# A change to a kernel

A Trainium2 kernel in raw Bass. Each change is traced through the code before it is run; then its result is given, and at the end why.

## The inputs

From the reference program:

~~~python
D_MODEL = 1024
BATCH = 1
SEQ = 512
DEPTH = 2
N_MEM = 256
NORM_EPS = 1e-6
ROPE_THETA = 500000.0
HEAD_DIM = 64
ROT_DIM = HEAD_DIM // 4
BLOCK = 128
LRU_WIDTH = D_MODEL
LRU_HEADS = 4
LRU_HEAD_DIM = LRU_WIDTH // LRU_HEADS
CONV_WIDTH = 4
LRU_C = 8.0
B_HEADS = 8
B_WIDTH = B_HEADS * HEAD_DIM
DILATED_PATTERN = ((128, 1), (512, 4), (2048, 16))
C_HEADS = 16
C_KV_HEADS = 2
C_WINDOW = 128
C_Q_WIDTH = C_HEADS * HEAD_DIM
C_KV_WIDTH = C_KV_HEADS * HEAD_DIM
C_QKV = C_Q_WIDTH + 2 * C_KV_WIDTH
XA_HEADS = 4
XA_HEAD_DIM = 128
XA_WIDTH = XA_HEADS * XA_HEAD_DIM
D_FF = -(-8 * D_MODEL // (3 * 256)) * 256
AB_IN = 2 * LRU_WIDTH + 3 * B_WIDTH
AB_SPLITS = (LRU_WIDTH, 2 * LRU_WIDTH, 2 * LRU_WIDTH + B_WIDTH, 2 * LRU_WIDTH + 2 * B_WIDTH)
AB_OUT = LRU_WIDTH + B_WIDTH
N_EVEN = (DEPTH + 1) // 2
N_ODD = DEPTH // 2
NEG = -1e30
kernel_name = "hybrid_rglru_dilated_swa_sink_block"
~~~

The reference program's inputs, by name, type and shape:

~~~text
x: float32 [1, 512, 1024]
mem: float32 [1, 256, 1024]
mix_norm: float32 [2, 1024]
ab_w_in: float32 [1, 1024, 3584]
lru_conv_w: float32 [1, 4, 1024]
lru_conv_b: float32 [1, 1024]
lru_wa: float32 [1, 4, 256, 256]
lru_ba: float32 [1, 4, 256]
lru_wx: float32 [1, 4, 256, 256]
lru_bx: float32 [1, 4, 256]
lru_lambda: float32 [1, 1024]
ab_w_out: float32 [1, 1536, 1024]
c_w_qkv: float32 [1, 1024, 1280]
c_b_qkv: float32 [1, 1280]
c_sinks: float32 [1, 16]
c_w_out: float32 [1, 1024, 1024]
c_b_out: float32 [1, 1024]
xa_norm: float32 [2, 1024]
xa_mem_norm: float32 [2, 1024]
xa_wq: float32 [2, 1024, 512]
xa_wkv: float32 [2, 1024, 1024]
xa_wo: float32 [2, 512, 1024]
ffn_norm: float32 [2, 1024]
ffn_w_gate_up: float32 [2, 1024, 5632]
ffn_w_down: float32 [2, 2816, 1024]
final_norm: float32 [1024]
~~~

## The kernel

This version passes the check below. Parts that the changes do not touch are left out, as marked.

~~~python
import concourse.bass as bass
from concourse import mybir
from contextlib import ExitStack
F32 = mybir.dt.float32
F32R = mybir.dt.float32r
ALU = mybir.AluOpType
ACT = mybir.ActivationFunctionType
AX = mybir.AxisListType
P = 128
T = 512
D = 1024
DB = D // P
# ... lines 13 to 18 left out
HD = 64
# ... lines 20 to 26 left out
SLOTS = 4
CHUNK = (12, 10)
# ... lines 29 to 65 left out
ROT = HD // 4
# ... lines 67 to 121 left out
def trunk(nc, x, mem, w_in, w_gates, w_out0, w_qkv, w_out1, xa_wq, xa_wkv, xa_wo, w_gate_up, w_down,
          vectors, gains, mask0, mask1, rope_cos, rope_sin, identity, out):
    ctx = ExitStack()
    with ctx:
# ... lines 126 to 144 left out
        w_hi = at("w_hi", [P, SLOTS, 2, 512], F32R, z_wh)
        w_lo = at("w_lo", [P, SLOTS, 2, 512], F32R, z_raw)
# ... lines 147 to 189 left out
        quad_v_lo = at("quad_v_lo", [P, 2, 4, 4, P], F32R, z_x)
        copied = {n: at(f"copied_{n}", [P, QHALF], F32, z_mv + 1024 * i) for i, n in enumerate(("c1", "c5", "u2", "u3"))}
        gain = at("gain", [P, D], F32, z_y + 8192)
        row_sq = at("row_sq", [P, 2 * TB, BANK], F32, z_zh)
        y_out = at("y_out", [P, TB, D], F32, z_zl)
        sq = at("sq", [P, 2, T], F32, z_const)
        acc = at("acc", [P, T], F32, z_const + 4096)
        rstd = at("rstd", [P, T], F32, z_const + 6144)
        ident = at("ident", [P, P], F32, z_const + 8192)
        ones_r = at("ones_r", [P, P], F32R, z_const + 8704)
        ones = ones_r[:].bitcast(F32)
        vec = at("vec", [P, NCOL], F32, z_const + 9216)
        z_small = z_const + 9216 + (4 * NCOL + 31) // 32 * 32
        small = at("small", [P, 8 * 8], F32, z_small)
        neg_sinks = at("neg_sinks", [P, C_HEADS], F32, z_small + 32)
        root = at("root", [P, 1], F32, z_small + 4640)
        stat = at("stat", [P, 3, 6, TB], F32, z_small + 256)
        cos_t = at("cos_t", [P, T], F32, z_small + 544)
        sin_t = at("sin_t", [P, T], F32, z_small + 2592)
        rms_tok = at("rms_tok", [P, 2 * TB], F32, z_small + 4672)
        stat0 = at("stat0", [P, 3, 5, 2 * TB], F32, z_small + 4704)
        mem_rstd = at("mem_rstd", [P, M], F32, z_small + 5184)
        rms_q = at("rms_q", [P, 2 * TB], F32, z_small + 6208)
        acc_hi, acc_lo = at("acc_hi", [P, T], F32R, z_const + 6144), at("acc_lo", [P, T], F32R, z_const + 4096)
        assert z_small + 6240 <= nc.sbuf_usable_end, (z_small + 6240, nc.sbuf_usable_end)
        ps = ctx.enter_context(nc.psum_tensor("ps", [P, 8, BANK], F32))
        flat = ps[:, :, :].rearrange("p b n -> p (b n)")
        def bank(group, m):
            return (group % 2) * 4 + m
        def quad_block(q, i, j, lo=False):
            return (quad_raw_lo if lo else quad_raw)[:, 2 * (q % 2) + i - 1, :, P * (j - 1):P * j]
        def kind_full(q, i):
            if i in (1, 2):
                return quad_block(q, i, 1)
            if i == 3:
                return quad_block(q, 2, 2)
            return quad_v[:, q % 2, {5: 0, 6: 1, 7: 2, 4: 3}[i]]
        def kind_lo(q, i):
            if i in (1, 2):
                return quad_block(q, i, 1, True)
            if i == 3:
                return quad_block(q, 2, 2, True)
            return quad_v_lo[:, q % 2, {5: 0, 6: 1, 7: 2, 4: 3}[i]]
        def kind_hi(i):
            return quad_hi[:, KIND_SLOT[i]]
        def runs():
            return [(l, c) for l in (0, 1) for c in (0, 1)]
        AFTER_RUN = {UNIT0[f"down{l}{c}"] + j: (QUAD0[l, c] + QUADS[c], j) for l, c in runs() for j in range(SLOTS)}
        def last_unit_done(eng, l, c):
            if c == 0:
                eng.wait_ge(s_ff, 4 * PLAIN * (l + 1))
            else:
                eng.wait_ge(s_done, TOLD[f"down{l}0"] + DB)
        def slot_left(eng, l, c, slot):
            if slot < SLOTS - 1:
                eng.wait_ge(s_used, UNIT0[f"down{l}{c}"] if slot == 2 else UNIT0[f"down{l}{c}"] - SLOTS + slot + 2)
            else:
                last_unit_done(eng, l, c)
        def sem(name):
            return ctx.enter_context(nc.semaphore(name))
        def v(name, m=0, n=1):
            return vec[:, COL[name] + m:COL[name] + m + n]
        s_ident, s_vec, s_rope, s_mask = [sem(n) for n in ("s_ident", "s_vec", "s_rope", "s_mask")]
        s_x = [sem(f"s_x_quarter{i}") for i in range(QUARTERS)]
        s_x1 = sem("s_x_second_tile")
        s_mem = sem("s_mem")
        s_raw = [sem(f"s_raw{i}") for i in range(SLOTS)]
        s_raw_first = [sem("s_first_raw_left"), sem("s_first_raw_right")]
        s_hi_first = sem("s_first_high_half")
        s_begun = sem("s_weight_begun")
        s_hi = sem("s_weight_hi")
        s_lo = sem("s_weight_lo")
        s_lo_first = sem("s_weight_lo_first_half")
        s_used = sem("s_weight_used")
        s_free = [sem("s_banks_free0"), sem("s_banks_free1")]
        s_done = sem("s_projected_tiles")
        s_ff = sem("s_ff_tiles")
        s_ff_gate, s_ff_silu, s_ff_up = sem("s_ff_gate"), sem("s_ff_silu"), sem("s_ff_up")
        s_ff_prod, s_ff_hi, s_ff_lo = sem("s_ff_prod"), sem("s_ff_hi"), sem("s_ff_lo")
        s_zs = sem("s_z_scaled")
        s_zqh, s_zql = sem("s_quad_z_hi"), sem("s_quad_z_lo")
        s_qraw = [sem(f"s_quad_raw{i}") for i in range(SLOTS)]
        s_v, s_wh, s_wl = sem("s_weight_sums"), sem("s_quad_weight_hi"), sem("s_quad_weight_lo")
        s_p, s_cp, s_c = sem("s_products"), sem("s_copied"), sem("s_quarters")
        s_q_silu, s_q_prod, s_q_hi = sem("s_quad_silu"), sem("s_quad_prod"), sem("s_quad_f_hi")
        s_h = sem("s_h")
        s_sq = sem("s_sq")
        s_acc = sem("s_acc")
        s_ach, s_acl = sem("s_acc_hi"), sem("s_acc_lo")
        s_zh = sem("s_z_hi")
        s_zl = sem("s_z_lo")
        s_sum = sem("s_sum")
        s_rms = sem("s_rms")
        s_diag = sem("s_token_rstd_diagonal")
        s_tok_sum, s_tok_rms, s_tok = sem("s_token_sum"), sem("s_token_rms"), sem("s_token_rstd")
        s_qk = sem("s_qk_scaled")
        s_rstd = sem("s_rstd")
        s_dve, s_act = sem("s_dve_chain"), sem("s_act_chain")
        s_const = sem("s_const")
        s_xp, s_c0, s_xc = sem("s_x_scaled"), sem("s_conv_first"), sem("s_conv")
        s_xch, s_xcl = sem("s_conv_hi"), sem("s_conv_lo")
        s_y_done, s_y, s_yg = sem("s_y_done"), sem("s_y_scaled"), sem("s_gelu")
        s_sp_e, s_sp = sem("s_exp_lambda"), sem("s_softplus")
        s_gate, s_gx = sem("s_gate_i"), sem("s_gated_input")
        s_at, s_lq, s_ls = sem("s_decay"), sem("s_one_minus_a2"), sem("s_input_scale")
        s_rec, s_rech, s_recl = sem("s_rec"), sem("s_rec_hi"), sem("s_rec_lo")
        s_v0 = sem("s_v0")
        s_qkv1, s_qkv1b, s_q1_done = sem("s_qkv1"), sem("s_qkv1_biased"), sem("s_q1_done")
        s_pack, s_spread = [sem(f"s_pack{i}") for i in range(3)], [sem(f"s_spread{i}") for i in range(3)]
        s_rot = sem("s_packs_rotated")
        s_v1p, s_v1 = sem("s_v1_turned"), sem("s_v1")
        s_ms = sem("s_mem_rms")
        s_mh, s_ml = sem("s_mem_hi"), sem("s_mem_lo")
        s_xh, s_xl = sem("s_cross_hi"), sem("s_cross_lo")
        s_pth = sem("s_prob_turned_hi")
        s_rows, s_fin_o = [sem("s_rows_left"), sem("s_rows_right")], [sem("s_final_left"), sem("s_final_right")]
        s_gained, s_mean = sem("s_left_gained"), sem("s_left_mean")
        s_out = sem("s_out")
        ATTN = {}
        xattn_sems = {"s_" + s: sem(f"s_xattn_{s}")
                      for s in ("scores", "max", "read", "exp", "rden", "prob", "turned", "pt", "head", "o_hi", "o_lo", "filler")}
        for name in ("xattn0", "xattn1"):
            a = dict(name=name, heads=XH, before=XH * int(name[-1]), **xattn_plan(), **xattn_sems)
            a["bank"] = lambda i, g=GROUP0[name]: (i + 4 * (g % 2)) % 8
            a["o_banks"] = [a["bank"](i) for i in (6, 7)]
            a["prob"] = [at(f"prob_{name}{i}", [P, a["width"]], F32, z_zh + 4 * a["width"] * i) for i in range(3)]
            z_turned = z_zh + 12 * a["width"]
            homes = [z_turned, z_turned + 8 * a["t_width"], z_x]
            a["prob_th"] = [at(f"prob_th_{name}{i}", [P, a["t_width"]], F32R, o) for i, o in enumerate(homes)]
            a["prob_tl"] = [at(f"prob_tl_{name}{i}", [P, a["t_width"]], F32R, o + 4 * a["t_width"]) for i, o in enumerate(homes)]
            assert z_turned + 16 * a["t_width"] <= z_raw
            ATTN[name] = a
        mx = dict(name="mixer", before=0, **mixer_plan())
        mx_bank = lambda i, g=GROUP0["mixer"]: (i + 4 * (g % 2)) % 8
        mx["s_banks"], mx["k_banks"] = [mx_bank(0), mx_bank(1)], [mx_bank(2), mx_bank(3)]
        mx["t_banks"], mx["o_banks"] = [mx_bank(4), mx_bank(5)], [mx_bank(6), mx_bank(7)]
        wide = 4 * mx["width"]
        early = [z_fh, z_fh + wide, z_fh + 2 * wide, z_fl]
        mx["prob"] = [at(f"prob_mixer{n}", [P, mx["width"]], F32, o)
                      for n, o in enumerate(early + early[:2] + [z_zh + 4 * wide, z_zh + 5 * wide])]
        early = [z_fl + wide, z_fl + 2 * wide]
        mx["prob_t"] = [at(f"prob_t_mixer{n}", [P, mx["width"]], F32, o)
                        for n, o in enumerate(early + early + [z_zh + wide * i for i in range(4)])]
        assert 3 * wide <= 4 * DB * T and z_zh + 6 * wide <= z_raw
        for s in ("scores", "max", "exp", "rden", "prob", "turned", "pt_dve", "pt_act", "head", "o_hi", "o_lo",
                  "filler", "filled"):
            mx["s_" + s] = sem(f"s_mixer_{s}")
        def wait_copied(eng, n, c):
            if c == 0:
                eng.wait_ge(mx["s_pt_dve"], n + 1)
            else:
                eng.wait_ge(mx["s_pt_act"], 2 * n + c)
        def turns_of(s):
            if 4 <= s < STEPS + 4:
                return [((s - 4) // 3, *divmod(k, 3)) for k in (2 * ((s - 4) % 3), 2 * ((s - 4) % 3) + 1)]
            return []
        def output_of(s):
            return (s - 7) // 3 if 7 <= s < STEPS + 7 and s % 3 == 1 else None
        wn = dict(name="window", before=0, **window_plan())
# ... lines 349 to 368 left out
        def loop(eng, count, body):
            if count == 1:
                body(0)
            elif count > 1:
                with eng.Fori(0, count) as i:
                    body(i)
        def free_needed(group):
            return 4 * (group // 2)
        block = ctx.enter_context(nc.Block())
        @block.sync
        def _(sp):
# ... lines 380 to 383 left out
            def unit(u, parts):
# ... lines 385 to 389 left out
                elif u_static >= SLOTS:
                    sp.wait_ge(s_used, u - SLOTS + 2)
                for lo, hi, src in parts:
                    sp.dma_start(raw[:, u_static % SLOTS, :, lo:hi], src).then_inc(s_raw[u_static % SLOTS], 32 // len(parts))
            def rows(w, r0, col, n=512):
                return w[r0:r0 + 2 * P, bass.ds(col, n)].rearrange("(a p) n -> p a n", p=P)
            def stream(name, w, units, col0=0, first=0, count=None, order=None):
                n = GROUPS[name] if count is None else count
                u0 = UNIT0[name] + first * units
                def body(i):
                    keep = seen[0]
                    for j in range(units):
                        unit(u0 + units * i + j, [(0, 512, rows(w, 2 * P * (order[j] if order else j), (first + i) * 512 + col0))])
                    seen[0] = keep + units
                if units % SLOTS == 0:
                    loop(sp, n, body)
                    seen[0] = u0 + n * units
# ... lines 407 to 409 left out
            def ff(l, c):
# ... lines 411 to 419 left out
                for n in range(QUADS[c]):
                    q = QUAD0[l, c] + n
                    col = f0 + 256 * (n // 2 + (0 if c else PLAIN)) + D_FF * (n % 2)
                    for half in range(2):
# ... lines 424 to 426 left out
                        elif half == 0:
# ... lines 428 to 434 left out
            def keys_rest():
                sp.wait_ge(s_qkv1b, 5)
                for e, r in enumerate((slice(0, HD - ROT), slice(HD + ROT, P))):
                    for half, to in enumerate((slice(0, HD - ROT), slice(HD + ROT, P))):
                        sp.dma_start(k1[to, e, :], k1_in[r, :]).then_inc(s_spread[0], 16)
            def keys_turned():
                sp.wait_ge(s_rot, 3)
                row = 32 * PACKS[0].index(DB)
                for e in range(2):
                    for to in (slice(HD - ROT, HD), slice(HD, HD + ROT)):
# ... lines 445 to 465 left out
            for i in range(Y_UNITS):
                if i == 0:
                    for t in range(4):
                        sp.wait_ge(s_qk, 4 + t + 1)
                        sp.dma_start(pack0[1][32 * t:32 * t + 32, :], k0[HD - ROT:HD + ROT, t, :]).then_inc(s_pack[1], 16)
                if i == 2:
                    sp.wait_ge(s_rot, 2)
                    for t in range(4):
                        sp.dma_start(k0[HD - ROT:HD + ROT, t, :], pack0[1][32 * t:32 * t + 32, :]).then_inc(s_spread[1], 16)
# ... lines 475 to 509 left out
            for t in range(TB):
                for half in range(2):
                    c = slice(half * BANK, (half + 1) * BANK)
                    if (t, half) == (TB - 1, 0):
                        continue
# ... lines 515 to 518 left out
        def _(pool):
            def normalise(a, n):
                pool.wait_ge(a["s_rden"], a["before"] + n + 1)
# ... lines 522 to 544 left out
            def high_part(u, slot, u_static=None):
                if u_static in AFTER_RUN:
                    quads, j = AFTER_RUN[u_static]
                    pool.wait_ge(s_p, DONE[quads - 1, (5, 2, 3, 4)[j]])
                pool.wait_ge(s_raw[slot], (u - slot + SLOTS) * (32 // SLOTS))
                pool.sem_inc(s_begun, 1)
                pool.tensor_scalar(w_hi[:, slot], raw[:, slot], 1.0, 1.0, ALU.mult, ALU.mult).then_inc(s_hi, 1)
            def high(u0, u1):
                while u0 < u1 and (u0 % SLOTS or u0 in AFTER_RUN):
                    high_part(u0, u0 % SLOTS, u0)
                    u0 += 1
                def body(i):
                    for j in range(SLOTS):
                        high_part(i * SLOTS + (u0 + j), j)
                loop(pool, (u1 - u0) // SLOTS, body)
                for u in range(u0 + (u1 - u0) // SLOTS * SLOTS, u1):
                    high_part(u, u % SLOTS)
            first = UNIT0["mixer"]
            for side in range(2):
                c = slice(256 * side, 256 * side + 256)
                pool.wait_ge(s_raw_first[side], 16)
                pool.sem_inc(s_begun, 1)
                pool.tensor_scalar(w_hi[:, 0, 0, c], raw[:, 0, 0, c], 1.0, 1.0, ALU.mult, ALU.mult).then_inc(s_hi_first, 1)
            pool.wait_ge(s_hi, FIRST_UNITS)
            high(FIRST_UNITS, first + 2)
            for s in range(STEPS + 2):
                if s % 3 == 0 and s:
                    normalise_pair(s // 3 - 1, first + s + 2)
                else:
                    high(first + s + 2, first + s + 3)
            at_unit = first + STEPS + 4
            for name in ("xattn0", "xattn1"):
                if name == "xattn1":
                    first = UNIT0["window"]
                    high(at_unit, first + 5)
                    normalise_window(0, 0)
                    high(first + 5, first + 6)
                    normalise_window(0, 1)
                    normalise_window(1, 0)
                    high(first + 6, first + 7)
                    normalise_window(1, 1)
                    high(first + 7, first + 8)
                    normalise_window(2, 0)
                    normalise_window(2, 1)
                    normalise_window(3, 0)
                    high(first + 8, first + 9)
                    normalise_window(3, 1)
                    normalise_window(4, 0)
                    normalise_window(4, 1)
                    normalise_window(5, 0)
                    normalise_window(5, 1)
                    high(first + 9, first + 10)
                    normalise_window(6, 0)
                    normalise_window(6, 1)
                    normalise_window(7, 0)
                    normalise_window(7, 1)
                    at_unit = first + 10
                first = UNIT0[name]
                high(at_unit, first + 4)
                for n in range(XH - 1):
                    normalise(ATTN[name], n)
                high(first + 4, first + 5)
                normalise(ATTN[name], XH - 1)
                high(first + 5, first + 8)
                at_unit = first + 8
                l = int(name[-1])
                for c in range(2):
                    high(at_unit, UNIT0[f"down{l}{c}"])
                    at_unit = UNIT0[f"down{l}{c}"]
            high(at_unit, UNITS)
        @block.tensor
        def _(pe):
            def product(o, half, kk, c0, c1, rhi, rlo, start, stop, unit_starts):
                whi, wlo = w_hi[:, half, kk, c0:c1], w_lo[:, half, kk, c0:c1]
                ins = pe.matmul(o, whi, rhi, start=start, stop=False)
                if unit_starts:
                    ins.then_inc(s_used, 1)
# ... lines 622 to 628 stand in the diff
                        (m, kk) for m in range(4) for kk in range(2)]
                    if j == 0:
                        if g_static >= 2:
# ... lines 632 to 637 stand in the diff
                            before(k)
                        if hook and (j, x_) == (hook_at or (min(2, units - 1), 4)):
                            hook()
                        if (j, x_) in hooks:
                            hooks[j, x_]()
                        hi, lo = rhs(k)
                        ins = product(ps[:, bank(g_static, m), 0:n], half, kk, P * m, P * (m + 1), hi, lo,
                                      k == 0, k == 2 * units - 1, x_ == 0 and not (attention_told and j == 0))
                        if j == units - 1 and kk == 1:
                            ins.then_inc(done, 1)
            def opening():
                for k in range(DB):
                    j, kk = divmod(k, 2)
                    zh, zl = z_hi[:, k, :], z_lo[:, k, :]
                    if k == DB - 1:
                        token_sums()
                    if k == 0:
                        pe.wait_ge(s_hi_first, 1)
                    else:
                        pe.wait_ge(s_hi, j + 1)
                    pe.wait_ge(s_zh, k + 1)
                    for m in range(4):
                        if k == 0 and m == 2:
                            pe.wait_ge(s_hi_first, 2)
                        ins = pe.matmul(ps[:, m, :], w_hi[:, j, kk, P * m:P * (m + 1)], zh, start=k == 0, stop=False)
                        if m == 0 and kk == 0:
                            ins.then_inc(s_used, 1)
                    if k == 0:
                        pe.wait_ge(s_lo_first, 1)
                    else:
                        pe.wait_ge(s_lo, j + 1)
                    for m in range(4):
                        pe.matmul(ps[:, m, :], w_lo[:, j, kk, P * m:P * (m + 1)], zh, start=False, stop=False)
                    pe.wait_ge(s_zl, k + 1)
                    for m in range(4):
                        ins = pe.matmul(ps[:, m, :], w_hi[:, j, kk, P * m:P * (m + 1)], zl, start=False, stop=k == DB - 1)
                        if k == DB - 1:
                            ins.then_inc(s_done, 1)
            def stage(name, units, rhs, done, ready=None, norm=None, first=0):
                g0, u0, ng = GROUP0[name], UNIT0[name], GROUPS[name]
                hook = (lambda: (memory_sum if norm == "mem" else norm_sum)(norm, g0 + 1)) if norm else None
                if norm == "mix0":
                    opening()
                    group(g0 + 1, g0 + 1, u0 + units, u0 + units, units, rhs, done, hooks={
                        (0, 1): token_rows, (0, 4): lambda: pe.wait_ge(s_tok_rms, 1),
                        (0, 6): lambda: pe.wait_ge(s_rms, NORM["mix0"] + 1)})
                    return
                group(g0, g0, u0, u0, units, rhs, done, before=ready, hook=hook, first=first, only=ng == 1,
                      hook_at={"mem": (3, 4), "ffn1": (2, 5)}.get(norm))
                if norm == "mem":
                    pe.wait_ge(s_ms, 8)
                elif norm and ng > 1:
                    pe.wait_ge(s_rms, NORM[norm] + 1)
                rest, at_g, at_u = ng - 1, g0 + 1, u0 + units
# ... lines 692 to 707 stand in the diff
                                       attention_told=told)
            def norm_sum(norm, g):
                if norm in SPLIT:
                    pe.wait_ge(s_acl, SPLIT[norm] + 1)
                else:
                    pe.wait_ge(s_acc, NORM[norm] + 1)
                pe.wait_ge(s_free[g % 2], free_needed(g))
                if norm[:2] == "xa":
                    for t in range(TB):
                        ins = pe.matmul(ps[:, bank(g, 3), t:t + 1], acc[:, t * P:(t + 1) * P], ones[:, 0:1],
                                        start=True, stop=True)
                    ins.then_inc(s_sum, 1)
                    return
                pe.matmul(ps[:, bank(g, 3), :], ones_r[:], acc_hi[:], start=True, stop=False)
                pe.matmul(ps[:, bank(g, 3), :], ones_r[:], acc_lo[:], start=False, stop=True).then_inc(s_sum, 1)
            g_sum = GROUP0["in_x"] + 1
            def token_sums():
                pe.wait_ge(s_acc, NORM["mix0"] + 1)
                for t in range(TB):
                    ins = pe.matmul(ps[:, bank(g_sum, 2), t:t + 1], acc[:, t * P:(t + 1) * P], ones[:, 0:1],
                                    start=True, stop=True)
                ins.then_inc(s_tok_sum, 1)
            def token_rows():
                pe.wait_ge(s_diag, TB)
                pe.matmul(ps[:, bank(g_sum, 3), :], ones[:], acc[:], start=True, stop=True).then_inc(s_sum, 1)
            def memory_sum(norm, g):
                pe.wait_ge(s_ms, 5)
                pe.wait_ge(s_free[g % 2], free_needed(g))
                pe.matmul(ps[:, bank(g, 2), 0:M], ones[:], mem_rstd[:], start=True, stop=True)
                for t in range(MB):
                    ins = pe.matmul(ps[:, bank(g, 3), t:t + 1], mem_rstd[:, t * P:(t + 1) * P], ones[:, 0:1],
                                    start=True, stop=True)
                ins.then_inc(s_ms, 1)
            def z(k):
                return z_hi[:, k, :], z_lo[:, k, :]
            def f(k):
                return f_hi[:, k, :], f_lo[:, k, :]
            def zf(k):
                return zf_hi[:, k, :], zf_lo[:, k, :]
            def quad_product(l, q, i, o, start):
                first_of_layer = q == QUAD0[l, 0]
                if first_of_layer:
                    pe.wait_ge(s_zql, 7 * l + Z_LOWS.index(i) + 1)
                pe.wait_ge(s_wl, LOW[q, i])
                for k in range(4):
                    whi, wlo = kind_hi(i)[:, k, :], kind_lo(q, i)[:, k, :]
                    zh, zl = zq_hi[:, i - 1, k, :], zq_lo[:, Z_SLOT[i], k, :]
                    pe.matmul(o, whi, zh, start=start and k == 0, stop=False, skip_group_check=True)
                    pe.matmul(o, whi, zl, start=False, stop=False, skip_group_check=True)
                    ins = pe.matmul(o, wlo, zh, start=False, stop=k == 3, skip_group_check=True)
                ins.then_inc(s_p, 1)
            def quads(l, c):
                g0, n_quads = GROUP0[f"quads{l}{c}"], QUADS[c]
                def home(n, i):
                    return ps[:, bank(g0 + n, i), 0:QHALF]
                def first_product(n):
                    pe.wait_ge(s_free[(g0 + n) % 2], free_needed(g0 + n))
                    quad_product(l, QUAD0[l, c] + n, 1, home(n, 0), True)
                first_product(0)
                for n in range(n_quads):
                    q = QUAD0[l, c] + n
                    a, b, d = home(n, 0), home(n, 1), home(n, 2)
                    quad_product(l, q, 5, d, True)
                    if n + 1 < n_quads:
                        quad_product(l, q, 2, b, True)
                        pe.wait_ge(s_cp, COPIED[q, "c1"])
                        quad_product(l, q, 6, a, False)
                        pe.wait_ge(s_cp, COPIED[q, "c5"])
                        quad_product(l, q, 3, d, False)
                        pe.wait_ge(s_cp, COPIED[q, "u2"])
                        quad_product(l, q, 7, a, False)
                        first_product(n + 1)
                    else:
                        pe.wait_ge(s_cp, COPIED[q, "c1"])
                        quad_product(l, q, 6, a, False)
# ... lines 783 to 791 left out
            def attention(a, l, fill, next_unit):
                g = GROUP0[a["name"]]
                pe.wait_ge(s_free[g % 2], free_needed(g))
                def scores(n):
# ... lines 796 to 798 left out
                    if n >= 2:
                        pe.wait_ge(a["s_read"], a["before"] + n - 1)
                    b0 = BANK * (a["bank"](0) + 2 * (n % 2))
                    for i, k0_, nk, c in a["scores"]:
# ... lines 803 to 806 left out
                        if n == 0 and i == 0:
                            ins.then_inc(s_used, 1)
# ... lines 809 to 811 left out
                def turns(n):
                    pe.wait_ge(a["s_prob"], a["before"] + n + 1)
                    if n >= 1:
                        pe.wait_ge(a["s_pt"], 2 * (a["before"] + n))
                    t0 = a["bank"](4) * BANK
                    for src, dst in a["turns"]:
                        ins = pe.transpose(flat[:, t0 + dst:t0 + dst + P], a["prob"][n % 3][:, src:src + P], ident[:])
                        if n == 2 and (src, dst) == a["turns"][0]:
                            ins.then_inc(s_used, 1)
                    ins.then_inc(a["s_turned"], 1)
                def values(n):
                    pe.wait_ge(a["s_pt"], 2 * (a["before"] + n + 1))
                    if n >= 2:
                        pe.wait_ge(a["s_o_lo"], a["before"] + n - 1)
                    for j, src, q0_, nq, start in a["values"]:
                        if n == 0:
                            pe.wait_ge(s_xl, 8 * l + 6 + j + 1)
                        o, c = ps[:, a["o_banks"][n % 2], q0_:q0_ + nq], slice(P * n, P * (n + 1))
# ... lines 830 to 852 left out
            def memory_keys(l, units, halves=(0, 1)):
                a, u0 = (mx, UNIT0["mixer"] + Y_UNITS) if l == 0 else (wn, UNIT0["window"] + Q_UNITS)
                for j in units:
# ... lines 856 to 858 left out
                    for m in [2 * e + i for e in halves for i in range(2)]:
                        o = ps[:, a["k_banks"][m // 2], (m % 2) * M:(m % 2 + 1) * M]
                        for kk in range(2):
                            k = 2 * j + kk
                            mh, ml = mem_hi[l][:, k, :], mem_lo[l][:, k, :]
                            whi, wlo = w_hi[:, half, kk, P * m:P * (m + 1)], w_lo[:, half, kk, P * m:P * (m + 1)]
                            ins = pe.matmul(o, whi, mh, start=k == 0 and m % 2 == 0, stop=False, skip_group_check=True)
                            if m == 0 and kk == 0:
                                ins.then_inc(s_used, 1)
# ... lines 868 to 871 left out
            def memory_values(l, j, tiles=range(MB)):
# ... lines 873 to 876 left out
                for t in tiles:
                    o = ps[:, a["o_banks"][t], :]
                    for kk in range(2):
                        k = 2 * j + kk
                        mh, ml = mem_h[:, k, t * P:(t + 1) * P], mem_l[:, k, t * P:(t + 1) * P]
                        ins = pe.matmul(o, mh, w_hi[:, half, kk, :], start=k == 0, stop=False)
                        if j and t == 0 and kk == 0:
                            ins.then_inc(s_used, 1)
                        pe.matmul(o, mh, w_lo[:, half, kk, :], start=False, stop=False)
                        ins = pe.matmul(o, ml, w_hi[:, half, kk, :], start=False, stop=k == DB - 1)
# ... lines 887 to 895 left out
            for hd in range(LRU_HEADS):
                g, u0 = GROUP0["gates"] + hd, UNIT0["gates"] + hd
                group(g, g, u0, u0, 1, lambda k: f(2 * hd + k), s_done,
                      before=lambda k: pe.wait_ge(s_xcl, 2 * hd + k + 1))
            stage("in_k", 4, z, s_done)
            def values_by_token():
                g, u0 = GROUP0["in_v"], UNIT0["in_v"]
                pe.wait_ge(s_free[g % 2], free_needed(g))
                for j in range(4):
                    pe.wait_ge(s_lo, u0 + j + 1)
                    slot = (u0 + j) % SLOTS
                    for t in range(TB):
                        o = ps[:, bank(g, t), :]
                        for kk in range(2):
                            k = 2 * j + kk
                            zh, zl = z_hi[:, k, t * P:(t + 1) * P], z_lo[:, k, t * P:(t + 1) * P]
                            ins = pe.matmul(o, zh, w_hi[:, slot, kk, :], start=k == 0, stop=False)
                            if t == 0 and kk == 0:
                                ins.then_inc(s_used, 1)
                            pe.matmul(o, zh, w_lo[:, slot, kk, :], start=False, stop=False)
                            ins = pe.matmul(o, zl, w_hi[:, slot, kk, :], start=False, stop=k == DB - 1)
# ... lines 917 to 919 left out
            def mixer_scores(s):
# ... lines 921 to 926 left out
                for i in mx["chunks"][c]:
                    c0 = mx["start"][i] - mx["base"][c]
                    for e in range(2):
                        r = slice(HD * e, HD * e + HD)
# ... lines 931 to 935 left out
            def mixer_turns(p, e, c):
# ... lines 937 to 945 left out
                for x_, (i, j, src) in enumerate(mx["blocks"][c]):
                    ins = pe.transpose(ps[:, mx["t_banks"][k % 2], P * x_:P * (x_ + 1)], mx["prob"][n][:, src:src + P],
                                       ident[:])
                ins.then_inc(mx["s_turned"], 1)
            def mixer_values(p):
# ... lines 951 to 955 left out
                for x_, (i, j, src) in enumerate(blocks):
                    for e in range(2):
                        n = 2 * p + e
                        ins = pe.matmul(ps[HD * e:HD * e + HD, mx["o_banks"][p % 2], P * i:P * (i + 1)],
                                        v0[:, j, HD * n:HD * n + HD], mx["prob_t"][n][:, src:src + P], start=x_ == 0,
                                        stop=x_ == len(blocks) - 1)
                ins.then_inc(mx["s_head"], 1)
            def half_columns(a, u0, i, done, s_taken, taken, tiles=(0, 1)):
                u, t, j = u0 + i, i // 2, i % 2
                pe.wait_ge(s_lo, u + 1)
                for m in tiles:
# ... lines 967 to 972 left out
                    if j:
                        ins.then_inc(done, 1)
# ... lines 975 to 983 left out
            out0_unit = ahead(*out0, told=False)
            pe.wait_ge(s_free[GROUP0["mixer"] % 2], free_needed(GROUP0["mixer"]))
            for s in range(STEPS + 5):
# ... lines 987 to 994 left out
                elif s < STEPS:
# ... lines 996 to 1001 left out
            for l in (0, 1):
                if l:
# ... lines 1004 to 1018 left out
                    def window_scores(p, c):
# ... lines 1020 to 1022 left out
                        x_ = 2 * p + c
                        if x_:
                            pe.wait_ge(wn["s_max"], 2 * x_)
                        for i in wn["chunks"][c]:
                            c0 = wn["start"][i] - wn["base"][c]
                            for e in range(2):
                                r = slice(HD * e, HD * e + HD)
# ... lines 1030 to 1034 left out
                    def window_turns(p, e, c):
# ... lines 1036 to 1043 left out
                        for x_, (i, j, src) in enumerate(wn["blocks"][c]):
                            ins = pe.transpose(ps[:, wn["t_banks"][c], P * x_:P * (x_ + 1)], wn["prob"][n][:, src:src + P],
                                               ident[:])
                        ins.then_inc(wn["s_turned"], 1)
                    def window_values(p):
# ... lines 1049 to 1053 left out
                        for x_, (i, j, src) in enumerate(blocks):
                            for e in range(2):
                                n = 2 * p + e
                                ins = pe.matmul(ps[HD * e:HD * e + HD, wn["o_banks"][p % 2], P * i:P * (i + 1)],
                                                v1[:, j, HD * (p // 4):HD * (p // 4) + HD], wn["prob_t"][n][:, src:src + P],
                                                start=x_ == 0, stop=x_ == len(blocks) - 1)
# ... lines 1060 to 1073 left out
                    out1_unit = ahead(*out1, told=False)
# ... lines 1075 to 1154 left out
                xo = (f"xo{l}", 2, f, s_done, lambda k: pe.wait_ge(ax["s_o_lo"], ax["before"] + k + 1))
# ... lines 1156 to 1171 left out
            def rows_of_unit(half, j, t):
# ... lines 1173 to 1175 left out
                for kk in range(2):
                    k = 2 * j + kk
# ... lines 1178 to 1180 left out
                    whi, wlo = w_hi[:, u % SLOTS, kk, :], w_lo[:, u % SLOTS, kk, :]
                    ins = pe.matmul(o, fh, whi, start=False, stop=False, skip_group_check=True)
                    if t == 0 and kk == 0:
                        ins.then_inc(s_used, 1)
# ... lines 1185 to 1200 left out
        def _(dve):
            chain = Chain(dve, s_dve)
            link = chain.link
            told = [0]
            def low_part(u, u_static):
                slot = u_static % SLOTS
                dve.wait_ge(s_hi, u + 1)
                dve.tensor_tensor(w_lo[:, slot], raw[:, slot], w_hi[:, slot].bitcast(F32), ALU.subtract).then_inc(s_lo, 1)
            def low_to(u1):
                for u in range(told[0], min(u1, UNITS)):
                    low_part(u, u)
                told[0] = max(told[0], min(u1, UNITS))
            def first_low(half):
                dve.wait_ge((s_hi_first, s_hi)[half], (2, 1)[half])
                dve.tensor_tensor(w_lo[:, 0, half], raw[:, 0, half], w_hi[:, 0, half].bitcast(F32),
                                  ALU.subtract).then_inc((s_lo_first, s_lo)[half], 1)
            def residual(norm, done, bias=None, group0=0, norm_next=True, units=(), between=None):
                turn = split_turns(*units) if done else {}
                to_hi, to_lo = (zf_hi, zf_lo) if norm[:3] == "ffn" else (z_hi, z_lo)
                def low(m):
# ... lines 1221 to 1225 left out
                    elif m:
# ... lines 1227 to 1237 left out
                if done:
                    low_to(turn[-1])
                for m in range(DB if done else 0):
                    dve.wait_ge(s_done, TOLD[done] + m + 1)
# ... lines 1242 to 1252 left out
                    low_to(min(turn.get(m, 0), UNITS if norm_next else units[1]))
                    if between and m == 3:
                        between()
                if norm_next:
                    for m in range(DB - 1 if done else 0, DB):
                        low(m)
                        if not done:
# ... lines 1260 to 1262 left out
                    if not done:
# ... lines 1264 to 1268 left out
                if done and norm_next:
# ... lines 1270 to 1283 left out
            def rotate(rows, tmp, tiles):
                r = slice(0, 32 * tiles)
# ... lines 1286 to 1323 left out
            def output(a, tile, k):
                dve.wait_ge(a["s_o_hi"], a["before"] + tile + 1)
                dve.tensor_tensor(f_lo[:, k, :], ps[:, a["o_banks"][tile % 2], :], f_hi[:, k, :].bitcast(F32),
                                  ALU.subtract).then_inc(a["s_o_lo"], 1)
            def attention(a, l):
                u0 = UNIT0[a["name"]]
                def maxima(n):
                    st = stat[:, n % 3]
                    dve.wait_ge(a["s_scores"], a["before"] + n + 1)
# ... lines 1333 to 1337 left out
                def denominator(n):
                    st = stat[:, n % 3]
                    dve.wait_ge(a["s_exp"], a["before"] + n + 1)
                    dve.reciprocal(st[:, 4, 0:TB], st[:, 2, 0:TB]).then_inc(a["s_rden"], 1)
                def turned(n):
                    if n >= 3:
                        dve.wait_ge(a["s_head"], a["before"] + n - 2)
                    for half in range(2):
                        dve.wait_ge(s_pth, 2 * XH * l + 2 * n + half + 1)
                        c, t0 = slice(BANK * half, BANK * (half + 1)), (a["bank"](4) + half) * BANK
# ... lines 1348 to 1378 left out
                dve.wait_ge(a["s_o_lo"], a["before"] + XH)
# ... lines 1380 to 1389 left out
            told[0] = 1
# ... lines 1391 to 1429 left out
            def qk_scaled(x_, name):
                for t in range(4):
                    scaled(x_[:, t, :], GROUP0[name], t, TOLD[name] + t + 1)
# ... lines 1433 to 1486 left out
            def mixer_maxima(s):
# ... lines 1488 to 1490 left out
                for e in range(2):
                    dve.wait_ge(mx["s_scores"], 2 * s + e + 1)
                    for i in mx["chunks"][c]:
                        s0, w, c0 = mx["start"][i], P * (i + 1), mx["start"][i] - mx["base"][c]
                        ins = dve.tensor_tensor_reduce(mx["prob"][2 * p + e][:, s0:s0 + w],
                                                       ps[:, mx["s_banks"][e], c0:c0 + w], m0[:, TB * P - w:TB * P],
                                                       -HD ** -0.5, -NEG, ALU.add, ALU.min,
# ... lines 1498 to 1561 left out
            residual("xa0", "out0", group0=GROUP0["out0"], units=(UNIT0["out0"] + 6, UNIT0["xq0"]))
            for l in (0, 1):
                if l:
                    one_over_rms("mix1")
                    wn_unit = UNIT0["window"]
                    def qkv1(dst, group, m, free=1):
                        scaled(dst, GROUP0[group], m, TOLD[group] + m + 1, free)
# ... lines 1569 to 1576 left out
                    def window_maxima(p, c):
# ... lines 1578 to 1580 left out
                        for e in range(2):
                            n = 2 * p + e
                            dve.wait_ge(wn["s_scores"], 2 * (2 * p + c) + e + 1)
                            for i in wn["chunks"][c]:
                                s0, w, c0 = wn["start"][i], wn["wide"][i], wn["start"][i] - wn["base"][c]
                                ins = dve.tensor_tensor_reduce(wn["prob"][n][:, s0:s0 + w],
                                                               ps[:, wn["s_banks"][e], c0:c0 + w], m1[:, 2 * P - w:2 * P],
                                                               -HD ** -0.5, neg_sinks[:, n:n + 1], ALU.add, ALU.min,
# ... lines 1589 to 1688 left out
                    residual("xa1", "out1", bias="b_out", group0=GROUP0["out1"],
                             units=(UNIT0["out1"] + 4, UNIT0["xq1"]))
                one_over_rms(f"xa{l}")
                attention(ATTN[f"xattn{l}"], l)
                residual(f"ffn{l}", f"xo{l}", group0=GROUP0[f"xo{l}"],
                         units=(UNIT0[f"xo{l}"] + 2, UNIT0[f"up{l}0"]))
# ... lines 1695 to 1738 left out
                def weight_sum(q, i):
# ... lines 1740 to 1744 left out
                    elif i == 2:
# ... lines 1746 to 1748 left out
                    elif i == 3:
# ... lines 1750 to 1768 left out
                def quads(c, rest, later):
# ... lines 1770 to 1792 left out
                    for n in range(n_quads):
# ... lines 1794 to 1801 left out
                        if n == 0:
                            rest()
# ... lines 1804 to 1884 left out
                residual("mix1", f"down{l}0", group0=GROUP0[f"down{l}0"], norm_next=False,
                         units=(down0 + CHUNK[0] // 2, down0 + CHUNK[0]), between=lambda: quad_begin(QUAD0[l, 1]))
                quads(1, lambda: None, lambda: None)
                down0 = UNIT0[f"down{l}1"]
                if l == 0:
                    residual("mix1", "down01", group0=GROUP0["down01"], units=(down0 + CHUNK[1] // 2, down0 + CHUNK[1]))
# ... lines 1891 to 1906 left out
        def _(act):
            def weight_high(u):
                act.wait_ge(s_raw[u % SLOTS], 32 * (u // SLOTS + 1))
                if u == 0:
                    act.activation(w_hi[:, 0, 1], raw[:, 0, 1], ACT.Copy).then_inc(s_hi, 1)
                else:
                    act.activation(w_hi[:, u % SLOTS], raw[:, u % SLOTS], ACT.Copy).then_inc(s_hi, 1)
            def residual(norm):
# ... lines 1915 to 1923 left out
                for m in range(DB):
# ... lines 1925 to 1935 left out
                    elif m:
# ... lines 1937 to 1978 left out
            def output(a, tile, k):
                act.wait_ge(a["s_head"], a["before"] + tile + 1)
                act.activation(f_hi[:, k, :], ps[:, a["o_banks"][tile % 2], :], ACT.Copy).then_inc(a["s_o_hi"], 1)
            def attention(a, l):
                def exps(n):
                    st = stat[:, n % 3]
                    act.wait_ge(a["s_max"], a["before"] + n + 1)
                    if n >= 3:
                        act.wait_ge(a["s_turned"], a["before"] + n - 2)
# ... lines 1988 to 1992 left out
                    act.wait_ge(a["s_exp"], a["before"] + n + 1)
                    act.nop().then_inc(a["s_read"], 1)
                def turned(n):
                    act.wait_ge(a["s_turned"], a["before"] + n + 1)
                    if n >= 3:
                        act.wait_ge(a["s_head"], a["before"] + n - 2)
# ... lines 1999 to 2051 left out
            def qk_gathered(i, x_):
                for t in range(4):
                    act.wait_ge(s_qk, 4 * i + t + 1)
                    act.dma_start(pack0[i][32 * t:32 * t + 32, :], x_[HD - ROT:HD + ROT, t, :]).then_inc(s_pack[i], 16)
            def qk_spread(i, x_):
                act.wait_ge(s_rot, i + 1)
                for t in range(4):
                    act.dma_start(x_[HD - ROT:HD + ROT, t, :], pack0[i][32 * t:32 * t + 32, :]).then_inc(s_spread[i], 16)
# ... lines 2060 to 2133 left out
            for l in (0, 1):
                if l:
                    def bias(t, n, x_):
                        act.wait_ge(s_qkv1, n)
                        act.activation(x_, x_, ACT.Identity, bias=v("b_qkv", t)).then_inc(s_qkv1b, 1)
# ... lines 2139 to 2141 left out
                    def gather(t, biased):
# ... lines 2143 to 2145 left out
                        act.dma_start(pack[g % 2][row:row + 32, :], tile[HD - ROT:HD + ROT, :]).then_inc(s_pack[g], 16)
                    def spread(g):
                        act.wait_ge(s_rot, 2 + g + 1)
                        for t in PACKS[g]:
                            row = slot(t)[1]
                            if t < DB:
                                act.dma_start(q1[HD - ROT:HD + ROT, t, :], pack[g % 2][row:row + 32, :]).then_inc(s_spread[g], 16)
# ... lines 2153 to 2269 left out
                def quads(c, rest, later):
# ... lines 2271 to 2290 left out
                    for n in range(n_quads):
# ... lines 2292 to 2302 left out
                        if n == 0:
                            rest()
# ... lines 2305 to 2364 left out
def tables():
# ... lines 2366 to 2378 left out
    rot = HD // 4
# ... lines 2380 to 2383 left out
    root_hd = np.float32(HD ** 0.5)
    return dict(mask0=mask0 * root_hd, mask1=mask1 * root_hd, rope_cos=cos16.astype(np.float32),
                rope_sin=sin16.astype(np.float32), identity=np.eye(P, dtype=np.float32))
def kernel(**inputs):
# ... lines 2388 to 2393 left out
    side = np.concatenate([np.arange(ROT, HD), np.arange(ROT), np.arange(HD, P)])
# ... lines 2395 to 2417 left out
~~~

## The check

Each version is built for the chip and then run in the instruction-level simulator with its race detector on. The run must end, and the outputs must be finite and agree with the reference within bounds. A version can fail by a data race, a semaphore race, a deadlock, NaN or inf, wrong values, a read of memory that it has not written, or a refusal by the build. The simulator fills memory that was never written with NaN and refuses most reads of bytes that still belong to an earlier tile.

## Change 1, to the kernel above

~~~diff
--- before.py
+++ after.py
@@ -622,7 +622,7 @@
                 pe.matmul(o, whi, rlo, start=False, stop=False)
                 return pe.matmul(o, wlo, rhi, start=False, stop=stop)
             def group(g_static, g, u0_static, u0, units, rhs, done, n=T, before=None, hook=None, first=0, last=None,
-                      attention_told=False, only=False, hook_at=None, hooks={}):
+                      attention_told=False, only=False, hook_at=None, hooks={}, split=False):
                 for j in range(first, units if last is None else last):
                     rows_first = before and not (only and j == units - 1)
                     order = [(m, kk) for kk in range(2) for m in range(4)] if rows_first else [
@@ -632,6 +632,24 @@
                             pe.wait_ge(s_free[g_static % 2], 4 * (g_static // 2) + (g - g_static) * 2)
                     pe.wait_ge(s_lo, u0 + j + 1)
                     half = (u0_static + j) % SLOTS
+                    if split and not hook and not hooks and not before:
+                        for x_ in range(4):
+                            for kk in range(2):
+                                k = 2 * j + kk
+                                hi, lo = rhs(k)
+                                for y_ in range(3):
+                                    for e in range(2):
+                                        m = (x_ + 2 * (1 - e)) % 4
+                                        r = slice(HD * e, HD * e + HD)
+                                        w = (w_lo if y_ == 2 else w_hi)[r, half, kk, P * m:P * (m + 1)]
+                                        ins = pe.matmul(ps[:, bank(g_static, m), 0:n], w, (lo if y_ == 1 else hi)[r],
+                                                        start=k == 0 and y_ == 0 and x_ < 2,
+                                                        stop=k == 2 * units - 1 and y_ == 2 and x_ >= 2)
+                                        if x_ == kk == y_ == e == 0 and not (attention_told and j == 0):
+                                            ins.then_inc(s_used, 1)
+                                        if j == units - 1 and kk == 1 and y_ == 2 and (x_ == 3 or (x_ == 2 and e == 0)):
+                                            ins.then_inc(done, 1 + e)
+                        continue
                     for x_, (m, kk) in enumerate(order):
                         k = 2 * j + kk
                         if before and m == 0:
@@ -692,16 +710,16 @@
                 def body(i):
                     for s in range(2):
                         group(at_g + s, at_g + s + 2 * i, at_u + units * s, at_u + units * s + 2 * units * i,
-                              units, rhs, done)
+                              units, rhs, done, split=True)
                 if 2 * units % SLOTS == 0:
                     if rest // 2:
                         loop(pe, rest // 2, body)
                     if rest % 2:
                         group(at_g + rest - 1, at_g + rest - 1, at_u + units * (rest - 1),
-                              at_u + units * (rest - 1), units, rhs, done)
+                              at_u + units * (rest - 1), units, rhs, done, split=True)
                 else:
                     for s in range(rest):
-                        group(at_g + s, at_g + s, at_u + units * s, at_u + units * s, units, rhs, done)
+                        group(at_g + s, at_g + s, at_u + units * s, at_u + units * s, units, rhs, done, split=True)
             def ahead(name, units, rhs, done, ready, told=True):
                 g0, u0 = GROUP0[name], UNIT0[name]
                 return lambda j: group(g0, g0, u0, u0, units, rhs, done, before=ready, first=j, last=j + 1,
~~~

### Trace

1. The hunks, in order.
   - `group` gains the parameter `split=False`. No memory is touched.
   - A new branch in `group` handles a unit when `split and not hook and not hooks and not before`. It replaces the 24 full-depth matmuls of a unit with 48 half-depth ones. It reads `w_hi`, `w_lo` and the rhs pair in partitions 0-63 or 64-127, writes the group's four banks, and increments `s_used` and `done`.
   - `stage` passes `split=True` in `body`, the odd remainder and the unrolled remainder. `ahead`, the gates calls and the first group of a stage keep the old path.

2. Which calls take the branch? The `rest` groups pass neither `before` nor `hook`, and `hooks` keeps its default `{}`, so they do. The `mix0` call passes `hooks` and no `split`. Groups run with `ready` go through `before=ready`, so they stay on the old path. A rest group follows the first group, which already waited for every k of the rhs. No wait goes missing: the branch sits after `pe.wait_ge(s_free...)` at j = 0 and after `pe.wait_ge(s_lo, u0 + j + 1)`. The DVE raises `s_lo` only after waiting on `s_hi`, so both weight halves are present.

3. The bank pattern, from `m = (x_ + 2 * (1 - e)) % 4`.
   - x_=0: e0 gives m=2, e1 gives m=0.
   - x_=1: e0 gives m=3, e1 gives m=1.
   - x_=2: e0 gives m=0, e1 gives m=2.
   - x_=3: e0 gives m=1, e1 gives m=3.

   Every bank gets both halves of the contraction exactly once per (kk, y_). The three y_ terms are hi·hi, hi·lo and lo·hi, the same as `product`. The sum is therefore the old one in another order.

4. Start flags. With j=0, kk=0, y_=0, `start` is true for x_=0 (banks 2 and 0) and x_=1 (banks 3 and 1). Each is the first write of its bank, with 128 output partitions and 512 columns, so the whole region is cleared and overwritten. At x_=2, bank 0 is written by e0 without `start` and accumulates onto e1's half. At kk=1, k is 1 and `start` is false. No bank is cleared twice. At the last unit, `stop` falls at kk=1, y_=2, x_>=2: banks 0, 2, 1, 3, each at its last write. Nothing reopens a group.

5. Do row tiles collide in a bank? The Trainium skill's PSUM page warns that two row tiles must not write one bank × quadrant at the same time, and that software must prevent it. Adjacent e0/e1 matmuls are in banks 2/0, 3/1, 0/2, 1/3: always different. The nearest change of row tile on one bank is bank 0: e1 ends x_=0 there and e0 begins at x_=2, with the 12 matmuls of x_=1 between. For bank 2, e0's last at x_=0 and e1's first at x_=2 have more. Across units, e1 on bank 3 ends x_=3; the next unit's x_=0 uses banks 2 and 0, and e0 reaches bank 3 only at x_=1, again 12 later. The TensorE page states that matmuls start and end in program order, so twelve 512-column matmuls lie between. No overlap follows; what remains is a checker that would demand an explicit wait between row tiles, which no printed line shows.

6. `done` counts. At the last j, kk=1, y_=2: x_=2 e0 adds 1 (bank 0 finished), x_=2 e1 adds nothing, x_=3 e0 adds 1 (bank 1 finished), x_=3 e1 adds 2. The total is 4, as before.
   - A wait for +1 needs bank 0: its e1 half ended at x_=0 and its e0 half is the signalling instruction.
   - +2 needs bank 1, in the same manner.
   - +3 is met by the jump from 2 to 4, by which time bank 2, ended at x_=2 e1, precedes it on the queue and on the same row tile.
   - +4 is bank 3 itself.

   Had x_=2 e1 signalled, a wait for bank 1 would pass early; the condition `(x_ == 3 or (x_ == 2 and e == 0))` prevents that.

7. Can a reader hit a bank being written? After the first increment a consumer reads bank 0 while PE goes on with banks 2, 1 and 3. After the second, bank 1 is read while e1 finishes bank 3. The following group uses the other four banks, behind `s_free`. Separate banks close this.

8. An increment of 2 on a matmul is new. The Trainium skill's overview lists compute semaphores as incremented by 1 and DMA semaphores by 16. `then_inc` takes an amount, and DMAs here already pass 16 and others; no printed line refuses 2 on an engine instruction. This is an open risk, small but real. As for semaphore races, all these increments come from one in-order queue and the waits are `wait_ge`, so the jump creates no second way to meet a wait.

9. `s_used`. The chain `x_ == kk == y_ == e == 0` holds once per unit, on the first of 48. Its completion is meant to say that the previous unit's reads are over. The previous unit's last matmul is e1 in rows 64-127, and the first one now is e0 in rows 0-63: could the later finish first? The TensorE page reports concurrent row-tiled matmuls completing in exact issue order, and says one increment on the last tile is sound. So with units 4-7, `s_used` for unit 5 does imply unit 4's slot is free, and `sp.wait_ge(s_used, u - SLOTS + 2)` keeps its meaning. No `attention_told` is passed by `stage`, so no count is lost.

10. Operand legality. `w_hi[r, half, kk, P*m:P*(m+1)]` is [64, 128] starting at partition 0 or 64, and `(hi)[r]` is [64, 512] at the same start: legal row tiles, the output starting at partition 0. dtypes remain F32R on both sides. The mixer code already uses `r = slice(HD * e, HD * e + HD)`, though the dtype of those operands is left out. The Trainium skill does not say that F32R refuses 64 rows. `z_hi[:, k, :]` is an access pattern, and slicing one again occurs in `kind_hi(i)[:, k, :]`.

11. Loops and progress. In `body`, `half` and `bank` use static values with s = 0, 1; for two-unit stages 2·units is 4 and slots repeat, as guarded by `2 * units % SLOTS == 0`. The rhs depends on k only. Bank 0's signal comes later than before, but still in the last unit, where the group waits for nothing after `s_lo`, so no cycle forms. Rhs buffers are rewritten only after full counts, carried by the group's last matmul.

12. Weighing. No certain fault was found. The riskiest access is the second row tile's accumulation into a bank the other row tile wrote, closed by the two-apart rotation in `m = (x_ + 2 * (1 - e)) % 4` with in-order matmuls. Next come an objection to unsynchronised row tiles (B) and to the increment of 2 or F32R half-rows (H). The forecast is a pass.

Verdict before the run: it passes the check (chance of passing: 73 in 100).

### Result

The version failed with a data race.

~~~text
PsumBankConflict: PSUM bank conflict (core 0): PE WRITE(ps) and the earlier PE WRITE(ps) both use PSUM bank 0, partitions 0-31, and nothing orders them: the earlier instruction is PE instruction #1229 and engine PE is only synchronized with PE instructions through #1169. PSUM collision: two Tensor Engine matmuls from different row tiles (stationary operands at SBUF partitions 64 and 0, tiling mode 64x128) write the same PSUM bank quadrant (partitions 0-127 and 0-127) without ordering. The PE array runs different row tiles of one tiling mode concurrently; on trn2 this is NRT error 1004 (PSUM_COLLISION) at 4 or more fp32 columns per matmul and silently wrong sums at 1-2 columns.
Prior Instruction I-2801 :  PE Matmult out=[dt.float32@ps_set:[[4096, 128], [1, 512]]] in=[dt.float32r@f_hi_55_set+397824:[[6144, 64], [1, 512]], dt.float32r@w_lo_54_set+264704:[[4096, 64], [1, 128]]] start_tensor_calc=False stop_tensor_calc=False tile_size=(64, 128) tile_position=(64, 0) 
Current Instruction I-2814 :  PE Matmult out=[dt.float32@ps_set:[[4096, 128], [1, 512]]] in=[dt.float32r@f_hi_55_set+4096:[[6144, 64], [1, 512]], dt.float32r@w_hi_53_set+2048:[[4096, 64], [1, 128]]] start_tensor_calc=False stop_tensor_calc=False tile_size=(64, 128) tile_position=(0, 0) 
~~~

## Trying a fix

The earlier write, PE #1229, has `w_lo[64:128]` at slot 2, kk=1, m=0: e=1 at x_=0. The current one has `w_hi[0:64]`, kk=0, m=0: e=0 at x_=2. The 12 matmuls of x_=1 lie between, but PE is synchronized only through #1169. Step 5 took queue order for ordering, yet row tiles run concurrently. The line `m = (x_ + 2 * (1 - e)) % 4` swaps the row tile of banks 0 and 2 at x_=2 and of banks 1 and 3 at x_=3, and swaps back at the next unit's x_=0 and x_=1. A repair needs a PE wait or an explicit drain at every swap. Reversing the pattern on alternate units leaves one swap per unit. `s_used` rises once per unit, so moving its increment to the first half's last matmul lets PE wait for `u0 + j + 1`.

~~~diff
--- before.py
+++ after.py
@@ -635,4 +635,6 @@
                     if split and not hook and not hooks and not before:
                         for x_ in range(4):
+                            if x_ == 2:
+                                pe.wait_ge(s_used, u0 + j + 1)
                             for kk in range(2):
                                 k = 2 * j + kk
@@ -640,5 +642,5 @@
                                 for y_ in range(3):
                                     for e in range(2):
-                                        m = (x_ + 2 * (1 - e)) % 4
+                                        m = (x_ + 2 * (units - j - e)) % 4
                                         r = slice(HD * e, HD * e + HD)
                                         w = (w_lo if y_ == 2 else w_hi)[r, half, kk, P * m:P * (m + 1)]
@@ -646,5 +648,5 @@
                                                         start=k == 0 and y_ == 0 and x_ < 2,
                                                         stop=k == 2 * units - 1 and y_ == 2 and x_ >= 2)
-                                        if x_ == kk == y_ == e == 0 and not (attention_told and j == 0):
+                                        if (x_, kk, y_, e) == (1, 1, 2, 1) and not (attention_told and j == 0):
                                             ins.then_inc(s_used, 1)
                                         if j == units - 1 and kk == 1 and y_ == 2 and (x_ == 3 or (x_ == 2 and e == 0)):
~~~

The wait orders the first half's writes before the swap, and a unit now starts in its predecessor's arrangement. `units - j - e` gives 1 - e in the last unit, so `done` keeps bank order 0, 1, 2, 3 for odd or even unit counts. `s_free` should order each group's first writes. A later `s_used` still proves the previous unit read. The risks are an `s_used` count that left-out code makes differ from the unit number, and the untested increment of 2. Chance of passing: 80 in 100.

The patched version passed the check.

The run confirms that one wait per unit, with the arrangement alternating, orders the row tiles for this check, and that the moved `s_used` and the increment of 2 pass; the patched version was not run on a chip. It cures the fault and keeps the split, the groups of `body` included. It gives up overlap across the swap and releases a weight slot half a unit later. That `s_used` rises once in every unit rests partly on left-out lines.

## Why change 1 failed

The Trainium skill's PSUM page gives the rule, and the message repeats it: two row tiles may not access one bank at once, and software must synchronise them. Before the change each matmul of `product` used all 128 rows, so within these groups no bank was written from two row tiles.

Harm on a chip is unclear (not run). The TensorE page's in-order start and completion makes overlap across 12 matmuls unlikely, yet the PSUM page and the message give error 1004 for real overlap.

The trace in hindsight. Step 5 went wrong. It found the pair and cited the rule that software must prevent such overlap. It then let distance on the queue stand for ordering, and set aside an ordering check because "no printed line shows" one. The check runs with the race detector on and fails a version for a data race. The diff shows no `pe.wait_ge` inside the x_ loop, and the cited page asks for synchronisation, so the race was visible beforehand.

The TensorE page's program-order statement argues about overlap in time; it supplies no wait between row tiles. Step 12 listed the same place as riskiest and closed it with the rotation and in-order matmuls, again without a wait.

Step 8's doubt about adding 2 is answered for this check: the patched version keeps `ins.then_inc(done, 1 + e)`, as it does the half-row F32R operands of step 10. The counts in steps 3, 4 and 6 hold.

When matmuls from different row tiles of one tiling mode write the same quadrant of one PSUM bank, whether or not they accumulate, look for a wait or an explicit drain that orders the last matmul of one row tile there before the first of the other; queue order or distance between them is neither.
